# A change to a kernel

A Trainium2 kernel in Tile. Each change is traced through the code before it is run; then its result is given, and at the end why.

## The reference

~~~python
import jax, jax.numpy as jnp
from jax import lax
import numpy as np
D_MODEL = 1024
BATCH = 1
SEQ = 512
DEPTH = 2
CHUNK = 64
D_MIX = D_MODEL
GM_WIDTH = D_MIX // 2
GM_HEADS = 8
GM_HEAD_DIM = GM_WIDTH // GM_HEADS
GM_BLOCK = 128
SB_WIDTH = D_MIX - GM_WIDTH
SB_HEADS = 8
SB_HEAD_DIM = SB_WIDTH // SB_HEADS
SB_BLOCK = 128
IN_COLS = 2 * GM_WIDTH + 3 * SB_WIDTH
PEER_HEADS = 8
PEER_QUERY_DIM = 256
PEER_HALF = PEER_QUERY_DIM // 2
N_KEYS = 128
N_EXPERTS = N_KEYS * N_KEYS
PEER_TOPK = 16
PEER_BLOCK = 128
ADA_SCALE = 0.5
EPS = 1e-6
kernel_name = "hybrid_gmlp_stickbreaking_peer_adaln"
def rmsnorm(x, g):
    xf = x.astype(jnp.float32)
    y = xf * lax.rsqrt(jnp.mean(xf * xf, axis=-1, keepdims=True) + EPS)
    return (y * g.astype(jnp.float32)).astype(x.dtype)
def spatial_gating(u, v, ws, bs, v_gain):
    B, S, _ = v.shape
    pos_chunk = jnp.arange(GM_BLOCK) // CHUNK
    mask = pos_chunk[None, :] <= pos_chunk[:, None]
    w = jnp.where(mask[None], ws, jnp.zeros_like(ws))
    vh = v.reshape(B, S // GM_BLOCK, GM_BLOCK, GM_HEADS, GM_HEAD_DIM)
    vh = rmsnorm(vh, v_gain.reshape(GM_HEADS, GM_HEAD_DIM))
    z = jnp.einsum('hts,bnshc->bnthc', w, vh) + bs.T[None, None, :, :, None]
    return u * z.reshape(B, S, GM_WIDTH)
def stick_breaking(q, k, v):
    B, S, H, dh = q.shape
    scale = 1.0 / np.sqrt(dh)
    outs = []
    for i in range(S // SB_BLOCK):
        t0, t1 = i * SB_BLOCK, (i + 1) * SB_BLOCK
        qb, kb, vb = q[:, t0:t1], k[:, :t1], v[:, :t1]
        z = jnp.einsum('bthd,bshd->bhts', qb, kb).astype(jnp.float32) * scale
        t_idx = t0 + jnp.arange(SB_BLOCK)[:, None]
        s_idx = jnp.arange(t1)[None, :]
        causal = s_idx < t_idx
        log_beta = jax.nn.log_sigmoid(z)
        log_keep = jnp.where(causal, jax.nn.log_sigmoid(-z), 0.0)
        later = lax.cumsum(log_keep, axis=3, reverse=True) - log_keep
        a = jnp.where(causal, jnp.exp(log_beta + later), 0.0)
        outs.append(jnp.einsum('bhts,bshd->bthd', a.astype(vb.dtype), vb))
    return jnp.concatenate(outs, axis=1)
def mixer(h, w_in, gm_ws, gm_bs, gm_vnorm, out_norm_a, out_norm_b, w_out):
    B, S, _ = h.shape
    proj = h @ w_in
    a_u, a_v, sq, sk, sv = jnp.split(
        proj, [GM_WIDTH, 2 * GM_WIDTH, 2 * GM_WIDTH + SB_WIDTH, 2 * GM_WIDTH + 2 * SB_WIDTH], axis=-1)
    y_a = spatial_gating(jax.nn.gelu(a_u), jax.nn.gelu(a_v), gm_ws, gm_bs, gm_vnorm)
    hs = (B, S, SB_HEADS, SB_HEAD_DIM)
    y_b = stick_breaking(sq.reshape(hs), sk.reshape(hs), sv.reshape(hs)).reshape(B, S, SB_WIDTH)
    y = jnp.concatenate([rmsnorm(y_a, out_norm_a), rmsnorm(y_b, out_norm_b)], axis=-1)
    return y @ w_out
def peer_ffn(h, wq, k1, k2, u_tab, v_tab):
    B, S, D = h.shape
    hb = h.reshape((B * S) // PEER_BLOCK, PEER_BLOCK, D)
    def block(xb):
        q = (xb @ wq).reshape(PEER_BLOCK, PEER_HEADS, 2, PEER_HALF)
        s1 = jnp.einsum('phd,kd->phk', q[:, :, 0], k1).astype(jnp.float32)
        s2 = jnp.einsum('phd,kd->phk', q[:, :, 1], k2).astype(jnp.float32)
        v1, i1 = lax.top_k(s1, PEER_TOPK)
        v2, i2 = lax.top_k(s2, PEER_TOPK)
        cand = (v1[..., :, None] + v2[..., None, :]).reshape(PEER_BLOCK, PEER_HEADS, PEER_TOPK * PEER_TOPK)
        cand_id = (i1[..., :, None] * N_KEYS + i2[..., None, :]).reshape(PEER_BLOCK, PEER_HEADS, PEER_TOPK * PEER_TOPK)
        top_s, top_pos = lax.top_k(cand, PEER_TOPK)
        eid = jnp.take_along_axis(cand_id, top_pos, axis=-1)
        g = jax.nn.softmax(top_s, axis=-1)
        ue = u_tab[eid]
        ve = v_tab[eid]
        act = jax.nn.gelu(jnp.einsum('pd,phkd->phk', xb, ue))
        return jnp.einsum('phk,phkd->pd', g.astype(xb.dtype) * act, ve)
    return lax.map(block, hb).reshape(B, S, D)
def setup_inputs(seed: int = 0) -> dict:
    key = jax.random.key(seed)
    ks = jax.random.split(key, 20)
    f32 = jnp.float32
    nrm = lambda k, shape, s: jax.random.normal(k, shape, f32) * s
    L, D = DEPTH, D_MODEL
    return {
        "x": nrm(ks[0], (BATCH, SEQ, D), 1.0),
        "c": nrm(ks[1], (BATCH, D), 1.0),
        "ada_w": nrm(ks[2], (L, D, 6 * D), ADA_SCALE * D ** -0.5),
        "ada_b": nrm(ks[3], (L, 6 * D), 0.02),
        "norm_mix": 1.0 + nrm(ks[4], (L, D), 0.05),
        "norm_ffn": 1.0 + nrm(ks[5], (L, D), 0.05),
        "w_in": nrm(ks[6], (L, D, IN_COLS), D ** -0.5),
        "gm_ws": nrm(ks[7], (L, GM_HEADS, GM_BLOCK, GM_BLOCK), GM_BLOCK ** -0.5),
        "gm_bs": 1.0 + nrm(ks[8], (L, GM_HEADS, GM_BLOCK), 0.1),
        "gm_vnorm": 1.0 + nrm(ks[9], (L, GM_WIDTH), 0.05),
        "out_norm_a": 1.0 + nrm(ks[10], (L, GM_WIDTH), 0.05),
        "out_norm_b": 1.0 + nrm(ks[11], (L, SB_WIDTH), 0.05),
        "w_out": nrm(ks[12], (L, D_MIX, D), D_MIX ** -0.5),
        "peer_wq": nrm(ks[13], (L, D, PEER_HEADS * PEER_QUERY_DIM), D ** -0.5),
        "peer_k1": nrm(ks[14], (L, N_KEYS, PEER_HALF), PEER_HALF ** -0.5),
        "peer_k2": nrm(ks[15], (L, N_KEYS, PEER_HALF), PEER_HALF ** -0.5),
        "peer_u": nrm(ks[16], (L, N_EXPERTS, D), D ** -0.5),
        "peer_v": nrm(ks[17], (L, N_EXPERTS, D), PEER_HEADS ** -0.5),
        "final_norm": 1.0 + nrm(ks[18], (D,), 0.05),
    }
def reference(x, c, ada_w, ada_b, norm_mix, norm_ffn, w_in, gm_ws, gm_bs, gm_vnorm,
              out_norm_a, out_norm_b, w_out, peer_wq, peer_k1, peer_k2, peer_u, peer_v,
              final_norm):
    c_act = jax.nn.silu(c)
    for l in range(DEPTH):
        mod = c_act @ ada_w[l] + ada_b[l]
        sh1, sc1, g1, sh2, sc2, g2 = jnp.split(mod[:, None, :], 6, axis=-1)
        h = rmsnorm(x, norm_mix[l]) * (1.0 + sc1) + sh1
        x = x + g1 * mixer(h, w_in[l], gm_ws[l], gm_bs[l], gm_vnorm[l],
                           out_norm_a[l], out_norm_b[l], w_out[l])
        h = rmsnorm(x, norm_ffn[l]) * (1.0 + sc2) + sh2
        x = x + g2 * peer_ffn(h, peer_wq[l], peer_k1[l], peer_k2[l], peer_u[l], peer_v[l])
    return rmsnorm(x, final_norm)
_drawn_inputs = setup_inputs
def setup_inputs(seed=0):
    import zlib
    import numpy as np
    out = dict(_drawn_inputs(seed))
    spreads = {}
    factors = {'norm_ffn': 2.988, 'gm_vnorm': 4.664, 'out_norm_a': 3.31, 'out_norm_b': 3.27}
    for name, (base, spread) in spreads.items():
        noise = np.random.default_rng([zlib.crc32(name.encode()), seed]).standard_normal(out[name].shape)
        drawn = base * np.exp(spread * noise) if base else spread * noise
        out[name] = __import__('jax').numpy.asarray(drawn.astype(out[name].dtype))
    for name, factor in factors.items():
        out[name] = (out[name] * factor).astype(out[name].dtype)
    return out
~~~

## The kernel

This version passes the check below. Parts that the changes do not touch are left out, as marked.

~~~python
from contextlib import ExitStack
import numpy as np
import concourse.bass as bass
import concourse.tile as tile
from concourse import mybir
from concourse.masks import make_identity
from concourse._compat import with_exitstack
F32 = mybir.dt.float32
F32R = mybir.dt.float32r
F16 = mybir.dt.float16
BF16 = mybir.dt.bfloat16
I32 = mybir.dt.int32
U32 = mybir.dt.uint32
AF = mybir.ActivationFunctionType
OP = mybir.AluOpType
AX = mybir.AxisListType
PSUM = bass.MemoryType.PSUM
P = 128
L = 2
S = 512
D = 1024
KD = D // P
NTT = S // P
NDT = 3
ND = NDT * P
GT = 3
NH = 8
NK = 128
TOPK = 16
NEXP = NK * NK
EPS = 1e-6
UNIT = 16
NUNIT = NK // UNIT
CH = 2 * UNIT
RING = 3 * UNIT
TG = 16
TB = 512 // CH
GSC = 32768.0
NEG = -3.0e38
NB = [16 // (a + 1) for a in range(16)]
ST = [sum(NB[:a]) for a in range(16)]
NCAND = sum(NB)
PLAN = [((3,), 0, 0),
        ((-1, 4), None, 45), ((-2, 5), 1, 24),
        ((-3, 6), None, 45), ((-4, 7), 2, 24),
        ((-5, 8), None, 45), ((-6,), 3, 4),
        ((-7,), None, 34), ((-8,), None, 35)]
@with_exitstack
def trunk(ctx: ExitStack, tc: tile.TileContext, x, rows1, rows2, ada, w_qk, w_row, w_o, wq, kt, wst,
          vnorm, fnorm, ut, u_rows, v_rows, out):
    nc = tc.nc
    V, A, G, T = nc.vector, nc.scalar, nc.gpsimd, nc.tensor
    cp = ctx.enter_context(tc.tile_pool(name="const", bufs=1))
    st = ctx.enter_context(tc.tile_pool(name="stream", bufs=2))
    xs = cp.tile([P, NTT, D], F32, name="xs")
    for t in range(NTT):
        nc.sync.dma_start(out=xs[:, t], in_=x[t * P:(t + 1) * P, :])
    ident = cp.tile([P, P], F32, name="ident")
    make_identity(nc, ident)
    mhalf = cp.tile([P, 32], F32, name="mhalf")
    V.memset(mhalf, -0.5)
    identb = cp.tile([P, P], BF16, name="identb")
    V.tensor_copy(identb, ident)
    mneg = cp.tile([P, P], BF16, name="mneg")
    V.memset(mneg, 0.0)
    G.affine_select(mneg, mneg, pattern=[[1, P]], compare_op=OP.is_gt, fill=-1.0e30,
                    base=0, channel_multiplier=-1)
    tri0 = cp.tile([P, 2, P], F32, name="tri0")
    V.memset(tri0, -1.0)
    G.affine_select(tri0[:, 0], tri0[:, 0], pattern=[[-1, P]], compare_op=OP.is_ge, fill=0.0,
                    base=0, channel_multiplier=1)
    tri = cp.tile([P, 2, P], F32R, name="tri")
    V.tensor_copy(tri, tri0)
    cols1 = cp.tile([P, P], F32, name="cols1")
    cols2 = cp.tile([P, 40], F32, name="cols2")
    cact = cp.tile([P, KD], F32, name="cact")
    ones = cp.tile([P, 1], F32, name="ones")
    V.memset(ones, 1.0)
    modc = cp.tile([P, L, 48], F32, name="modc")
    def split(dst_hi, dst_lo, src, eng=A):
        if eng is A:
            A.activation(dst_hi, src, AF.Copy)
        else:
            V.tensor_copy(dst_hi, src)
        V.tensor_tensor(dst_lo, src, dst_hi.bitcast(F32), OP.subtract)
    def weights(src):
        raw = st.tile([P, D], F32, name="raw", bufs=3)
        nc.sync.dma_start(out=raw, in_=src)
        hi = st.tile([P, D], F32R, name="hi", bufs=2)
        lo = st.tile([P, D], F32R, name="lo", bufs=2)
        split(hi, lo, raw)
        return hi, lo
    def mm3(o, lh, ll, rh, rl, first, last):
        T.matmul(o, lh, rh, start=first, stop=False)
        T.matmul(o, lh, rl, start=False, stop=False)
        T.matmul(o, ll, rh, start=False, stop=last)
    def ahead(items, n=1):
        ready = []
        for i in range(len(items) + n):
            if i < len(items):
                ready.append(items[i][0]())
            if i >= n:
                items[i - n][1](ready.pop(0))
    def rsqrt_mean(dst, ss, n, w):
        ms = cp.tile([P, 32], F32, name="ms", bufs=2)
        V.tensor_scalar(ms[:, :w], ss, 1.0 / n, EPS, OP.mult, OP.add)
        G.tensor_tensor(dst, ms[:, :w], mhalf[:, :w], OP.pow)
    def col(l, j):
        return cols1[:, 96 + j * 16 + l * 8:96 + j * 16 + l * 8 + 8]
    xstat = [None] * NTT
    def stats(t, sink):
        ss = cp.tile([P, 1], F32, name="ss", bufs=4)
        A.activation(sink, xs[:, t], AF.Square, accum_out=ss)
        xstat[t] = cp.tile([P, 1], F32, name=f"rs{t}", bufs=2)
        rsqrt_mean(xstat[t], ss, D, 1)
    def normed(pool, ps, l, which, dst, after=None):
        sc = pool.tile([P, KD], F32, name="sc")
# ... lines 118 to 120 left out
        for t in [GT] + list(range(NDT)):
            xn = pool.tile([P, D], F32, name="xn", bufs=2)
            V.tensor_scalar_mul(xn, xs[:, t], xstat[t])
            for half in range(2):
                pt = ps.tile([P, 4, P], F32, name="b")
                tk = pool.tile([P, 4, P], F32, name="tk", bufs=2)
                for kk in range(4):
                    k = half * 4 + kk
                    T.transpose(pt[:, kk], xn[:, k * P:(k + 1) * P], ident)
                    A.activation(tk[:, kk], pt[:, kk], AF.Identity, scale=sc[:, k:k + 1],
                                 bias=m[:, 24 * which + k:24 * which + k + 1])
                hi, lo = dst(t, slice(half * 4, half * 4 + 4))
                split(hi, lo, tk, V)
                if after is not None:
                    after(t, half, tk)
    mod_todo = [(l, g, k) for l in range(L) for g in range(6) for k in range(KD)]
    mod_acc = [None]
    def mod_steps(pool, ps, n):
        for _ in range(min(n, len(mod_todo))):
            l, g, k = mod_todo.pop(0)
            aw = pool.tile([P, D], F32, name="aw", bufs=4)
            nc.sync.dma_start(out=aw, in_=ada[l, k * P:(k + 1) * P, g * D:(g + 1) * D])
            if k == 0:
                m = mod_acc[0] = pool.tile([P, D], F32, name="ma", bufs=2)
# ... lines 145 to 148 left out
            if k == KD - 1:
                pm = ps.tile([P, 512], F32, name="b")
                for i in range(KD):
                    T.matmul(pm[:, i:i + 1], m[:, i * P:(i + 1) * P], ones, start=True, stop=True)
                V.tensor_add(modc[:, l, g * 8:g * 8 + 8], pm[:, :8], cols1[:, l * 48 + g * 8:l * 48 + g * 8 + 8])
    def gate_rows(ps, tag, l, g):
        row = cp.tile([P, D], F32, name="grow")
        for half in range(2):
            pg = ps.tile([P, 512], F32, name=tag)
            for kk in range(4):
                c = 24 * g + 16 + half * 4 + kk
                T.transpose(pg[:, kk * P:(kk + 1) * P], modc[:, l, c:c + 1].to_broadcast([P, P]), ident)
            A.activation(row[:, half * 512:(half + 1) * 512], pg, AF.Copy)
        return row
    def residual(row, acc, t, half, tmp):
        sl = slice(half * 512, (half + 1) * 512)
        V.tensor_mul(tmp, acc, row[:, sl])
        V.tensor_add(xs[:, t, sl], xs[:, t, sl], tmp)
    PAIRS = [[(0, 3), (1, 3), (2, 3), (3, 3), (0, 0)], [(0, 1), (1, 1), (0, 2), (1, 2), (2, 2)]]
    SUMS = [[(0, 3, 3), (0, 2, 2), (0, 0, 1)], [(0, 0, 1), (2, 2, 4), (2, 0, 3)]]
    def mixer(l):
        with tc.tile_pool(name="mx", bufs=1) as mx:
            hh = mx.tile([P, KD, S], F32R, name="hh")
            hl = mx.tile([P, KD, S], F32R, name="hl")
            y = mx.tile([P, NTT, D], F32, name="y")
            qk = mx.tile([P, 8, S], F32, name="qk")
            u_, v_, vv = [mx.tile([P, NTT, 512], F32, name=f"uvw{g}") for g in range(3)]
            ws = mx.tile([P, NH, P], F32, name="ws")
            vnr = mx.tile([P, 512], F32, name="vnr")
            ssy = mx.tile([P, 2, NTT], F32, name="ssy")
            rsy = mx.tile([P, 2, NTT], F32, name="rsy")
            ssv = mx.tile([P, NTT, NH], F32, name="ssv")
            rsv = mx.tile([P, NTT, NH], F32, name="rsv")
            fill = (lambda ps, n: mod_steps(mx, ps, n)) if l == 0 else (lambda ps, n: None)
            def ynorm(ps, g):
                for t in range(NTT):
                    A.activation(mx.tile([P, 512], F32, name="tk", bufs=2), y[:, t, g * 512:(g + 1) * 512],
                                 AF.Square, accum_out=ssy[:, g, t:t + 1])
                rsqrt_mean(rsy[:, g], ssy[:, g], 512, NTT)
                for t in range(NTT):
                    V.tensor_scalar_mul(y[:, t, g * 512:(g + 1) * 512], y[:, t, g * 512:(g + 1) * 512],
                                        rsy[:, g, t:t + 1])
                for k in range(4 * g, 4 * g + 4):
                    pt = ps.tile([P, S], F32, name="b")
                    for t in range(NTT):
                        T.transpose(pt[:, t * P:(t + 1) * P], y[:, t, k * P:(k + 1) * P], ident)
                    tk = mx.tile([P, S], F32, name="tk", bufs=2)
                    A.activation(tk, pt, AF.Copy, scale=cols2[:, l * 8 + k:l * 8 + k + 1])
                    split(hh[:, k], hl[:, k], tk, V)
            with tc.tile_pool(name="pps", bufs=8, space=PSUM) as ps, tc.tile_pool(name="nm", bufs=1) as nm:
                if l == 0:
                    r1 = nm.tile([P, P], F32, name="r1")
                    nc.sync.dma_start(out=r1, in_=rows1)
                    r2 = nm.tile([40, P], F32, name="r2")
                    nc.sync.dma_start(out=r2, in_=rows2)
                    pc = ps.tile([P, 512], F32, name="b")
# ... lines 205 to 208 left out
                    ce = nm.tile([P, KD], F32, name="ce")
# ... lines 210 to 213 left out
                    for t in range(NTT):
                        stats(t, y[:, t])
                    fill(ps, 2 * KD)
                normed(nm, ps, l, 0, lambda t, ks: (hh[:, ks, t * P:(t + 1) * P], hl[:, ks, t * P:(t + 1) * P]))
                def qk_item(j):
                    def use(w):
                        wh, wl = w
                        pq = ps.tile([P, S], F32, name="b")
                        for k in range(KD):
                            sl = slice(k * P, (k + 1) * P)
                            mm3(pq, wh[:, sl], wl[:, sl], hh[:, k], hl[:, k], k == 0, k == KD - 1)
                        A.activation(qk[:, j], pq, AF.Copy, scale=0.125 if j < 4 else 1.0)
                        fill(ps, 2)
                    return lambda: weights(w_qk[l, j]), use
                def row_items(src, evict):
                    pr = {}
                    def item(kk):
                        def use(w):
                            wh, wl = [a.rearrange("p (a b) -> p a b", a=2) for a in w]
                            for t in range(NTT):
                                if kk == 0:
                                    pr[t] = ps.tile([P, 512], F32, name="b")
                                ts = slice(t * P, (t + 1) * P)
                                for i in range(2):
                                    k = 2 * kk + i
                                    mm3(pr[t], hh[:, k, ts], hl[:, k, ts], wh[:, i], wl[:, i],
                                        k == 0, k == KD - 1)
                                if kk == 3:
                                    evict(t, pr[t])
                            fill(ps, 2)
# ... lines 244 to 247 left out
                def evict_v(t, pr):
                    A.activation(v_[:, t], pr, AF.Gelu_apprx_tanh)
                    A.activation(vsq[:, t], v_[:, t], AF.Square)
                    V.tensor_reduce(ssv[:, t], vsq[:, t].rearrange("p (h c) -> p h c", c=64), AX.X, OP.add)
                def vnormed():
                    rsqrt_mean(rsv.rearrange("p t h -> p (t h)"), ssv.rearrange("p t h -> p (t h)"), 64, 32)
                    V.tensor_mul(vsq.rearrange(heads, c=64), v_.rearrange(heads, c=64),
                                 rsv[:, :, :, None].to_broadcast([P, NTT, NH, 64]))
                    V.tensor_mul(v_, vsq, vnr[:, None, :].to_broadcast([P, NTT, 512]))
# ... lines 257 to 264 left out
            with tc.tile_pool(name="at", bufs=4) as at, \
                    tc.tile_pool(name="mps", bufs=2, space=PSUM) as ps, \
                    tc.tile_pool(name="zps", bufs=3, space=PSUM) as zps:
                def gating(h):
                    pz = ps.tile([P, NTT, 64], F32, name="b")
                    hs = slice(h * 64, (h + 1) * 64)
                    T.matmul(pz, ws[:, h], v_[:, :, hs], start=True, stop=True)
                    V.scalar_tensor_tensor(y[:, :, hs], pz, cols2[:, 24 + l * 8 + h:25 + l * 8 + h],
                                           u_[:, :, hs], op0=OP.add, op1=OP.mult)
                zs, parts = {}, {}
                halves = [[at.tile([P, 6, P], F32R, name=f"s{p_}{i}", bufs=1) for p_ in "hl"] for i in range(3)]
                for pair in halves:
                    for half in pair:
                        V.memset(half[:, 5].bitcast(F32), 0.0)
                tc.keep_in_program_order(A.preload_act_table_set("natural_log_exp_and_others"))
                def logits(n):
                    p_, r = divmod(n // 2, 2)
                    rw_ = slice(r * 64, (r + 1) * 64)
                    blocks = PAIRS[n % 2]
                    z = zs[n] = zps.tile([P, 8, P], F32, name="z")
                    for b, (i, t) in enumerate(blocks):
                        T.matmul(z[:, b], qk[rw_, 4 + p_, i * P:(i + 1) * P], qk[rw_, p_, t * P:(t + 1) * P],
                                 start=b in (0, 4), stop=False, skip_group_check=True)
                    for b, (i, t) in enumerate(blocks):
                        if i == t:
                            T.matmul(z[:, b], identb, mneg, start=False, stop=False, skip_group_check=True)
                    zf = z[:, :5]
                    e = at.tile([P, 5, P], F32, name="e")
# ... lines 293 to 295 left out
                    V.scalar_tensor_tensor(e, zf, 0.0, e, op0=OP.max, op1=OP.add)
                    sh, sl = halves[n % 3]
                    split(sh[:, :5], sl[:, :5], e, V)
                    parts[n] = (e, sh, sl)
                def keep_sums(n):
                    z = zs[n]
                    e, sh, sl = parts[n]
                    blocks = PAIRS[n % 2]
                    for part in (sh, sl):
                        for o, n_, m in SUMS[n % 2]:
                            src = part[:, m:m + 1].to_broadcast([P, n_, P]) if n_ != 0 else part[:, m:6:5 - m]
                            T.matmul(z[:, o:o + (n_ or 2)], tri[:, 1], src, start=False, stop=False,
                                     skip_group_check=True)
                    for part in (sh, sl):
                        T.matmul(z[:, 0:4], tri[:, 0], part[:, 0:4], start=False, stop=False, skip_group_check=True)
                        T.matmul(z[:, 4:6], tri[:, 0], part[:, 4:6], start=False, stop=False, skip_group_check=True)
                    A.activation(e, z[:, :5], AF.Exp)
                def values(n):
                    e = parts[n][0]
                    h = n // 2
                    blocks = PAIRS[n % 2]
                    po = ps.tile([P, 2, 64], F32, name="b")
                    tiles = sorted({t for _, t in blocks})
                    for b, (i, t) in enumerate(blocks):
                        T.matmul(po[:, tiles.index(t)], e[:, b], vv[:, i, h * 64:(h + 1) * 64],
                                 start=i == 0, stop=i == t)
                    d = tiles[1] - tiles[0]
                    A.activation(y[:, tiles[0]:tiles[1] + 1:d, 512 + h * 64:512 + (h + 1) * 64], po, AF.Copy)
                NU = 2 * NH
                for n in range(NU + 3):
# ... lines 326 to 334 left out
                        values(n - 3)
                    if n < NU:
                        fill(ps, 1)
            with tc.tile_pool(name="ops", bufs=8, space=PSUM) as ps:
                po = {}
                def out_item(half, kk):
                    def use(w):
                        wh, wl = [a.rearrange("p (a b) -> p a b", a=2) for a in w]
                        for t in range(NTT):
                            if kk == 0:
                                po[t] = ps.tile([P, 512], F32, name="b")
                            ts = slice(t * P, (t + 1) * P)
                            for i in range(2):
                                k = 2 * kk + i
                                mm3(po[t], hh[:, k, ts], hl[:, k, ts], wh[:, i], wl[:, i], k == 0, k == KD - 1)
                            if kk == 3:
                                residual(row[0], po[t], t, half, mx.tile([P, 512], F32, name="tk", bufs=2))
                                if half == 1:
                                    stats(t, y[:, t])
                        if half == 0 and kk == 0:
                            ynorm(ps, 1)
                            row[0] = gate_rows(ps, "b", l, 0)
                        fill(ps, 3)
                    return lambda: weights(w_o[l, half, kk]), use
                row = [None]
                ahead([out_item(half, kk) for half in range(2) for kk in range(4)])
                fill(ps, len(mod_todo))
    def peer(l):
        with tc.tile_pool(name="pe", bufs=1) as pe, \
                tc.tile_pool(name="ups", bufs=2, space=PSUM) as ups:
            hh = pe.tile([P, KD, S], F32R, name="hh")
            hl = pe.tile([P, KD, S], F32R, name="hl")
            hrow = pe.tile([P, D], F32, name="hrow")
            ids = pe.tile([P, P], I32, name="ids")
            gg = pe.tile([P, P], F32, name="gg")
            i1t = pe.tile([P, ND], F16, name="i1t")
            i2t = pe.tile([P, ND], F16, name="i2t")
            gt = pe.tile([P, 2, ND], F16, name="gt")
            act = pe.tile([P, RING, ND], F32, name="act")
            def u_item(b):
                def use(w):
                    uh, ul = w
                    pu = ups.tile([P, 512], F32, name="u")
                    for k in range(KD):
                        sl = slice(k * P, (k + 1) * P)
                        mm3(pu[:, :ND], uh[:, sl], ul[:, sl], hh[:, k, :ND], hl[:, k, :ND], k == 0, k == KD - 1)
                    A.activation(act[:, b % RING], pu[:, :ND], AF.Gelu_apprx_tanh)
                return lambda: weights(ut[l, b]), use
            with tc.tile_pool(name="tk", bufs=1) as tk, \
                    tc.tile_pool(name="tps", bufs=6, space=PSUM) as ps:
                ktt = tk.tile([P, 2, P], F32, name="ktt")
                nc.scalar.dma_start(out=ktt, in_=kt[l])
                with tc.tile_pool(name="nm", bufs=1) as nm:
                    def dst(t, ks):
                        return hh[:, ks, t * P:(t + 1) * P], hl[:, ks, t * P:(t + 1) * P]
                    def back(t, half, src):
                        if t == GT:
                            ph = ps.tile([P, 512], F32, name="b")
                            for kk in range(4):
                                T.transpose(ph[:, kk * P:(kk + 1) * P], src[:, kk], ident)
                            A.activation(hrow[:, half * 512:(half + 1) * 512], ph, AF.Copy)
                    normed(nm, ps, l, 1, dst, back)
                order = [GT] + [t for t in range(NTT) if t != GT]
                vals = {t: tk.tile([P, 16, 16], F32, name=f"vals{t}") for t in order}
                idx = {t: tk.tile([P, 16, 16], U32, name=f"idx{t}") for t in order}
                qts = {}
                def q_item(j):
                    def use(w):
                        wh, wl = w
                        pq = ps.tile([P, S], F32, name="b")
                        for k in range(KD):
                            sl = slice(k * P, (k + 1) * P)
                            mm3(pq, wh[:, sl], wl[:, sl], hh[:, k], hl[:, k], k == 0, k == KD - 1)
                        qts[j] = tk.tile([P, S], F32, name="qt", bufs=5)
                        A.activation(qts[j], pq, AF.Copy)
                        if ranked:
                            best(*ranked.pop(0))
                        if j % 4 == 3:
                            ranked.extend((t, j - 3, score(t, j - 3)) for t in order)
                    return lambda: weights(wq[l, j]), use
                ranked = []
                def score(t, j0):
                    psc = ps.tile([P, 4, P], F32, name="b")
                    for jj in range(4):
                        T.matmul(psc[:, jj], qts[j0 + jj][:, t * P:(t + 1) * P], ktt[:, jj % 2],
                                 start=True, stop=True)
                    s = tk.tile([P, 4, P], F32, name="sco", bufs=4)
                    A.activation(s, psc, AF.Copy)
                    return s
                def best(t, j0, s):
                    for jj in range(4):
                        j = j0 + jj
                        V.max(vals[t][:, j, 0:8], s[:, jj])
                        V.max_index(idx[t][:, j, 0:8], vals[t][:, j, 0:8], s[:, jj])
                        V.match_replace(s[:, jj], vals[t][:, j, 0:8], s[:, jj], NEG)
                        V.max(vals[t][:, j, 8:16], s[:, jj])
                        V.max_index(idx[t][:, j, 8:16], vals[t][:, j, 8:16], s[:, jj])
                with tc.tile_pool(name="pk", bufs=1) as pk:
                    startc = pk.tile([P, 16], F16, name="startc")
                    stepc = pk.tile([P, 16], F16, name="stepc")
                    jc = pk.tile([P, 16], F16, name="jc")
                    G.iota(jc, pattern=[[1, 16]], base=0, channel_multiplier=0, allow_small_or_imprecise_dtypes=True)
                    for a in range(16):
                        V.memset(startc[:, a:a + 1], float(ST[a]))
                        V.memset(stepc[:, a:a + 1], float(ST[a] - ST[a - 1]) if a else 0.0)
                    def pick(t):
                        v4 = vals[t].rearrange("p (h e) k -> p h e k", e=2)
                        cand = pk.tile([P, NH, NCAND], F32, name="cand")
# ... lines 443 to 448 left out
                        top = pk.tile([P, NH, 16], F32, name="top")
                        pos = pk.tile([P, NH, 16], U32, name="pos")
# ... lines 451 to 457 left out
                        g = gg if t == GT else pk.tile([P, P], F32, name="g")
# ... lines 459 to 461 left out
                        zz = pk.tile([P, NH], F32, name="zz")
# ... lines 463 to 465 left out
                        idf = pk.tile([P, 16, 16], F16, name="idf")
                        V.tensor_copy(idf, idx[t])
                        dif = pk.tile([P, 16, 16], F16, name="dif")
# ... lines 469 to 471 left out
                        posf = pk.tile([P, NH, 16], F16, name="posf")
                        V.tensor_copy(posf, pos)
                        th = pk.tile([P, NH, 16, 16], F16, name="th")
                        pr = pk.tile([P, NH, 16, 16], F16, name="pr")
                        full = [P, NH, 16, 16]
                        def lookup(dst, tab):
                            V.tensor_tensor(pr, th, tab, OP.mult)
                            V.tensor_reduce(dst.rearrange("p (h k) -> p h k", k=16), pr, AX.X, OP.add)
                        f1 = pk.tile([P, P], F32, name="f1")
                        f2 = pk.tile([P, P], F32, name="f2")
# ... lines 482 to 485 left out
                        bp = pk.tile([P, P], F16, name="bp")
# ... lines 487 to 494 left out
                        else:
                            ts = slice(t * P, (t + 1) * P)
                            pt = ps.tile([P, 4, P], F32, name="b")
                            T.transpose(pt[:, 0], f1, ident)
                            T.transpose(pt[:, 1], f2, ident)
                            T.transpose(pt[:, 2], g, ident)
                            V.tensor_copy(i1t[:, ts], pt[:, 0])
                            V.tensor_copy(i2t[:, ts], pt[:, 1])
                            V.tensor_scalar_mul(gt[:, 0, ts], pt[:, 2], GSC)
                            V.scalar_tensor_tensor(gt[:, 1, ts], pt[:, 2], GSC, gt[:, 0, ts], op0=OP.mult,
                                                   op1=OP.subtract)
                    def u_after(b):
                        prep, use = u_item(b)
                        def also(w):
                            use(w)
                            if b % 8 == 0:
                                best(*ranked.pop(0))
                            if b % 8 == 1:
                                pick(order[b // 8])
                        return prep, also
                    items = [q_item(j) for j in range(16)]
                    for b in range(2 * UNIT):
                        items.append(u_after(b))
                    ahead(items)
            with tc.tile_pool(name="gp", bufs=1) as gp, \
                    tc.tile_pool(name="vps", bufs=1, space=PSUM) as vps:
                iot = gp.tile([P, P, TG], F16, name="iot")
                G.iota(iot, pattern=[[1, P], [0, TG]], base=0, channel_multiplier=0,
                       allow_small_or_imprecise_dtypes=True)
                gacc = gp.tile([P, D], F32, name="gacc")
                dots = gp.tile([P, P], F32, name="dots")
                wgt = gp.tile([P, P], F32, name="wgt")
                V.memset(gacc, 0.0)
                acc = {}
                for t in range(NDT):
                    for half in range(2):
                        acc[t, half] = vps.tile([P, 512], F32, name=f"acc{t}{half}")
                def onehots(c, tg):
                    ts = slice(tg * TG, (tg + 1) * TG)
                    oa = gp.tile([P, P, TG], F16, name="oa", bufs=2)
                    V.tensor_tensor(oa, iot, i2t[:, None, ts].to_broadcast([P, P, TG]), OP.is_equal)
                    m = gp.tile([P, CH, TG], F16, name="om", bufs=1)
                    V.tensor_tensor(m, iot[:, c * CH:(c + 1) * CH], i1t[:, None, ts].to_broadcast([P, CH, TG]),
                                    OP.is_equal)
                    ob = gp.tile([P, 2, CH, TG], F16, name="ob", bufs=2)
                    V.tensor_tensor(ob, m[:, None].to_broadcast([P, 2, CH, TG]),
                                    gt[:, :, None, ts].to_broadcast([P, 2, CH, TG]), OP.mult)
                    return c, tg, oa, ob
                def spread(c, tg, oa, ob):
                    pgs = []
                    for q in range(TG // TB):
                        pg = ups.tile([P, TB, CH], F32, name="u")
                        for i in range(TB):
                            tt = q * TB + i
                            T.matmul(pg[:, i], oa[:, :, tt], ob[:, 0, :, tt], start=True, stop=False)
                            T.matmul(pg[:, i], oa[:, :, tt], ob[:, 1, :, tt], start=False, stop=True)
                        pgs.append(pg)
                    return c, tg, pgs
                def weigh(c, tg, pgs):
                    for q, pg in enumerate(pgs):
                        t0 = tg * TG + q * TB
                        b0 = 0
                        while b0 < CH:
                            s0 = (c * CH + b0) % RING
                            n = min(CH - b0, RING - s0)
                            w = act[:, s0:s0 + n, t0:t0 + TB]
                            V.scalar_tensor_tensor(w, pg[:, :, b0:b0 + n].rearrange("p t i -> p i t"),
                                                   1.0 / GSC, w, op0=OP.mult, op1=OP.mult)
                            b0 += n
                def v_item(b):
                    def prep():
                        v = weights(v_rows[l * NEXP + b * P:l * NEXP + (b + 1) * P, :])
                        wh = gp.tile([P, ND], F32R, name="wh", bufs=2)
                        wl = gp.tile([P, ND], F32R, name="wl", bufs=2)
                        split(wh, wl, act[:, b % RING])
                        return v + (wh, wl)
                    def use(w):
                        vh, vl, wh, wl = w
                        for t in range(NDT):
                            ts = slice(t * P, (t + 1) * P)
                            for half in range(2):
                                sl = slice(half * 512, (half + 1) * 512)
                                mm3(acc[t, half], wh[:, ts], wl[:, ts], vh[:, sl], vl[:, sl], b == 0, b == NK - 1)
                    return prep, use
                def gather(n):
                    r = gp.tile([P, D], F32, name="grow_", bufs=3)
                    G.indirect_dma_start(out=r, out_offset=None, in_=u_rows if n < P else v_rows,
                                         in_offset=bass.IndirectOffsetOnAxis(ap=ids[:, n % P:n % P + 1], axis=0))
                    if n < P:
                        V.scalar_tensor_tensor(r, r, 1.0, hrow, op0=OP.mult, op1=OP.mult,
                                               accum_out=dots[:, n:n + 1])
                        if n == P - 1:
                            A.activation(wgt, dots, AF.Gelu_apprx_tanh)
                            V.tensor_mul(wgt, wgt, gg)
                    else:
                        V.scalar_tensor_tensor(gacc, r, wgt[:, n - P:n - P + 1], gacc, op0=OP.mult, op1=OP.add)
                left = list(range(2 * P))
                def phase(items, chunk, gathers):
                    groups = [] if chunk is None else [(chunk, tg) for tg in range(ND // TG)]
                    n = len(items)
                    ready, hot, done, gone = [], [], 0, 0
                    spreads = []
                    def group_step(more):
                        if spreads:
                            weigh(*spreads.pop(0))
                        fresh = onehots(*groups[done]) if more else None
                        if hot:
                            spreads.append(spread(*hot.pop(0)))
                        if fresh:
                            hot.append(fresh)
                    for i in range(n + 1):
                        if i < n:
                            ready.append(items[i][0]())
                        want = min(len(groups), (i + 1) * len(groups) // n)
                        while done < want:
                            group_step(True)
                            done += 1
                        if i == n:
                            while hot or spreads:
                                group_step(False)
                        if i >= 1:
                            items[i - 1][1](ready.pop(0))
                        want = (i + 1) * gathers // n
                        while gone < want and left:
                            gather(left.pop(0))
                            gone += 1
                def U(u):
                    return [u_item(b) for b in range(u * UNIT, (u + 1) * UNIT)]
                def W(u):
                    return [v_item(b) for b in range(u * UNIT, (u + 1) * UNIT)]
                def mix(a, b):
                    return [i for ab in zip(a, b) for i in ab]
                manual = ExitStack()
                manual.enter_context(tc.manual_schedule())
                for p_ in PLAN:
                    items = [(U if k > 0 else W)(abs(k) - 1) for k in p_[0]]
                    phase(mix(*items) if len(items) == 2 else items[0], p_[1], p_[2])
                while left:
                    gather(left.pop(0))
                manual.close()
                row = gate_rows(ups, "u", l, 1)
                for t in [GT] + list(range(NDT)):
                    for half in range(2):
                        src = gacc[:, half * 512:(half + 1) * 512] if t == GT else acc[t, half]
                        tmp = gp.tile([P, D], F32, name="grow_", bufs=3)
                        residual(row, src, t, half, tmp[:, :512])
                    stats(t, gp.tile([P, D], F32, name="grow_", bufs=3))
    for l in range(L):
        mixer(l)
        peer(l)
    with tc.tile_pool(name="fin", bufs=1) as fin:
        fr = fin.tile([P, D], F32, name="fr")
        nc.sync.dma_start(out=fr, in_=fnorm.to_broadcast([P, D]))
        for t in [GT] + list(range(NDT)):
            o = fin.tile([P, D], F32, name="o", bufs=4)
            V.scalar_tensor_tensor(o, xs[:, t], xstat[t], fr, op0=OP.mult, op1=OP.mult)
            nc.sync.dma_start(out=out[t * P:(t + 1) * P, :], in_=o)
def lay_out(x, c, ada_w, ada_b, norm_mix, norm_ffn, w_in, gm_ws, gm_bs, gm_vnorm, out_norm_a, out_norm_b,
            w_out, peer_wq, peer_k1, peer_k2, peer_u, peer_v, final_norm):
    a = {}
    def blocks(w, n):
        return w.reshape(L, KD, P, n, P).transpose(0, 3, 2, 1, 4).reshape(L, n, P, D)
    def rowblocks(w, n):
        return w.reshape(L, 4, 2, P, n, 512).transpose(0, 4, 1, 3, 2, 5).reshape(L, n, 4, P, D)
    a["x"] = x.reshape(S, D)
    a["rows1"] = np.concatenate([ada_b.reshape(96, P), norm_mix.reshape(16, P), norm_ffn.reshape(16, P)])
# ... lines 661 to 671 left out
    a["fnorm"] = final_norm.reshape(1, D)
    a["ut"] = peer_u.reshape(L, NK, NK, KD, P).transpose(0, 1, 4, 3, 2).reshape(L, NK, P, D)
    a["u_rows"] = peer_u.reshape(L * NEXP, D)
    a["v_rows"] = peer_v.reshape(L * NEXP, D)
    return {k: np.ascontiguousarray(v) for k, v in a.items()}
def kernel(**inputs):
    import concourse.bacc as bacc
    from concourse.bass_utils import run_bass_kernel_spmd
    nc = bacc.Bacc("TRN2", target_bir_lowering=False, num_devices=1)
    arrays = lay_out(**{k: np.asarray(v) for k, v in inputs.items()})
    args = [nc.dram_tensor(f"in_{k}", v.shape, mybir.dt.from_np(v.dtype), kind="ExternalInput").ap()
            for k, v in arrays.items()]
    out = nc.dram_tensor("out_0", (S, D), F32, kind="ExternalOutput").ap()
    with tile.TileContext(nc) as tc:
        trunk(tc, *args, out)
    r = run_bass_kernel_spmd(nc, [{f"in_{k}": v for k, v in arrays.items()}], core_ids=[0])
    return r.results[0]["out_0"].reshape(1, S, D)
~~~

## The check

Each version is built for the chip and then run in the instruction-level simulator with its race detector on. The run must end, and the outputs must be finite and agree with the reference within bounds. A version can fail by a data race, a semaphore race, a deadlock, NaN or inf, wrong values, a read of memory that it has not written, or a refusal by the build. The simulator fills memory that was never written with NaN and refuses most reads of bytes that still belong to an earlier tile. Tile gives a tile its slot at its first write; tiles of one tag take their slots in the order in which the code first writes them, while other ready work may be reordered; a deadlock over slots is found when the kernel is built.

## Change 1, to the kernel above

~~~diff
--- before.py
+++ after.py
@@ -40,6 +40,7 @@
 NB = [16 // (a + 1) for a in range(16)]
 ST = [sum(NB[:a]) for a in range(16)]
 NCAND = sum(NB)
+LOOK = 2
 PLAN = [((3,), 0, 0),
         ((-1, 4), None, 45), ((-2, 5), 1, 24),
         ((-3, 6), None, 45), ((-4, 7), 2, 24),
@@ -65,12 +66,13 @@
     V.memset(mneg, 0.0)
     G.affine_select(mneg, mneg, pattern=[[1, P]], compare_op=OP.is_gt, fill=-1.0e30,
                     base=0, channel_multiplier=-1)
-    tri0 = cp.tile([P, 2, P], F32, name="tri0")
-    V.memset(tri0, -1.0)
-    G.affine_select(tri0[:, 0], tri0[:, 0], pattern=[[-1, P]], compare_op=OP.is_ge, fill=0.0,
-                    base=0, channel_multiplier=1)
     tri = cp.tile([P, 2, P], F32R, name="tri")
-    V.tensor_copy(tri, tri0)
+    with tc.tile_pool(name="init", bufs=1) as ip:
+        tri0 = ip.tile([P, 2, P], F32, name="tri0")
+        V.memset(tri0, -1.0)
+        G.affine_select(tri0[:, 0], tri0[:, 0], pattern=[[-1, P]], compare_op=OP.is_ge, fill=0.0,
+                        base=0, channel_multiplier=1)
+        V.tensor_copy(tri, tri0)
     cols1 = cp.tile([P, P], F32, name="cols1")
     cols2 = cp.tile([P, 40], F32, name="cols2")
     cact = cp.tile([P, KD], F32, name="cact")
@@ -86,8 +88,8 @@
     def weights(src):
         raw = st.tile([P, D], F32, name="raw", bufs=3)
         nc.sync.dma_start(out=raw, in_=src)
-        hi = st.tile([P, D], F32R, name="hi", bufs=2)
-        lo = st.tile([P, D], F32R, name="lo", bufs=2)
+        hi = st.tile([P, D], F32R, name="hi", bufs=3)
+        lo = st.tile([P, D], F32R, name="lo", bufs=3)
         split(hi, lo, raw)
         return hi, lo
     def mm3(o, lh, ll, rh, rl, first, last):
@@ -151,8 +153,7 @@
                 for i in range(KD):
                     T.matmul(pm[:, i:i + 1], m[:, i * P:(i + 1) * P], ones, start=True, stop=True)
                 V.tensor_add(modc[:, l, g * 8:g * 8 + 8], pm[:, :8], cols1[:, l * 48 + g * 8:l * 48 + g * 8 + 8])
-    def gate_rows(ps, tag, l, g):
-        row = cp.tile([P, D], F32, name="grow")
+    def gate_rows(row, ps, tag, l, g):
         for half in range(2):
             pg = ps.tile([P, 512], F32, name=tag)
             for kk in range(4):
@@ -335,7 +336,7 @@
                         values(n - 3)
                     if n < NU:
                         fill(ps, 1)
-            with tc.tile_pool(name="ops", bufs=8, space=PSUM) as ps:
+            with tc.tile_pool(name="ops", bufs=8, space=PSUM) as ps, tc.tile_pool(name="rg", bufs=1) as rg:
                 po = {}
                 def out_item(half, kk):
                     def use(w):
@@ -353,7 +354,7 @@
                                     stats(t, y[:, t])
                         if half == 0 and kk == 0:
                             ynorm(ps, 1)
-                            row[0] = gate_rows(ps, "b", l, 0)
+                            row[0] = gate_rows(rg.tile([P, D], F32, name="grow"), ps, "b", l, 0)
                         fill(ps, 3)
                     return lambda: weights(w_o[l, half, kk]), use
                 row = [None]
@@ -405,7 +406,7 @@
                         for k in range(KD):
                             sl = slice(k * P, (k + 1) * P)
                             mm3(pq, wh[:, sl], wl[:, sl], hh[:, k], hl[:, k], k == 0, k == KD - 1)
-                        qts[j] = tk.tile([P, S], F32, name="qt", bufs=5)
+                        qts[j] = tk.tile([P, S], F32, name="qt", bufs=4)
                         A.activation(qts[j], pq, AF.Copy)
                         if ranked:
                             best(*ranked.pop(0))
@@ -563,19 +564,19 @@
                             b0 += n
                 def v_item(b):
                     def prep():
-                        v = weights(v_rows[l * NEXP + b * P:l * NEXP + (b + 1) * P, :])
-                        wh = gp.tile([P, ND], F32R, name="wh", bufs=2)
-                        wl = gp.tile([P, ND], F32R, name="wl", bufs=2)
-                        split(wh, wl, act[:, b % RING])
-                        return v + (wh, wl)
+                        return weights(v_rows[l * NEXP + b * P:l * NEXP + (b + 1) * P, :])
+                    def near():
+                        ks = slice(b % 2 * NDT, b % 2 * NDT + NDT)
+                        wh, wl = hh[:, ks, ND:], hl[:, ks, ND:]
+                        split(wh, wl, act[:, b % RING].rearrange("p (t c) -> p t c", c=P))
+                        return wh, wl
                     def use(w):
                         vh, vl, wh, wl = w
                         for t in range(NDT):
-                            ts = slice(t * P, (t + 1) * P)
                             for half in range(2):
                                 sl = slice(half * 512, (half + 1) * 512)
-                                mm3(acc[t, half], wh[:, ts], wl[:, ts], vh[:, sl], vl[:, sl], b == 0, b == NK - 1)
-                    return prep, use
+                                mm3(acc[t, half], wh[:, t], wl[:, t], vh[:, sl], vl[:, sl], b == 0, b == NK - 1)
+                    return prep, use, near
                 def gather(n):
                     r = gp.tile([P, D], F32, name="grow_", bufs=3)
                     G.indirect_dma_start(out=r, out_offset=None, in_=u_rows if n < P else v_rows,
@@ -592,7 +593,7 @@
                 def phase(items, chunk, gathers):
                     groups = [] if chunk is None else [(chunk, tg) for tg in range(ND // TG)]
                     n = len(items)
-                    ready, hot, done, gone = [], [], 0, 0
+                    ready, hot, done, gone, close = [], [], 0, 0, {}
                     spreads = []
                     def group_step(more):
                         if spreads:
@@ -602,22 +603,24 @@
                             spreads.append(spread(*hot.pop(0)))
                         if fresh:
                             hot.append(fresh)
-                    for i in range(n + 1):
-                        if i < n:
-                            ready.append(items[i][0]())
-                        want = min(len(groups), (i + 1) * len(groups) // n)
-                        while done < want:
-                            group_step(True)
-                            done += 1
-                        if i == n:
-                            while hot or spreads:
-                                group_step(False)
-                        if i >= 1:
-                            items[i - 1][1](ready.pop(0))
-                        want = (i + 1) * gathers // n
-                        while gone < want and left:
-                            gather(left.pop(0))
-                            gone += 1
+                    for i in range(-LOOK, n):
+                        if i >= 0:
+                            want = min(len(groups), (i + 1) * len(groups) // n)
+                            while done < want:
+                                group_step(True)
+                                done += 1
+                            want = (i + 1) * gathers // n
+                            while gone < want and left:
+                                gather(left.pop(0))
+                                gone += 1
+                        if i + LOOK < n:
+                            ready.append(items[i + LOOK][0]())
+                        if 0 <= i + 1 < n and len(items[i + 1]) > 2:
+                            close[i + 1] = items[i + 1][2]()
+                        if i >= 0:
+                            items[i][1](ready.pop(0) + close.get(i, ()))
+                    while hot or spreads:
+                        group_step(False)
                 def U(u):
                     return [u_item(b) for b in range(u * UNIT, (u + 1) * UNIT)]
                 def W(u):
@@ -632,7 +635,7 @@
                 while left:
                     gather(left.pop(0))
                 manual.close()
-                row = gate_rows(ups, "u", l, 1)
+                row = gate_rows(gp.tile([P, D], F32, name="grow_", bufs=3), ups, "u", l, 1)
                 for t in [GT] + list(range(NDT)):
                     for half in range(2):
                         src = gacc[:, half * 512:(half + 1) * 512] if t == GT else acc[t, half]
~~~

### Trace

1. Hunks in order.
 - `LOOK = 2`: a new constant.
 - `tri0` moves from pool `const` to a short-lived pool `init`; `tri` stays in `const`.
 - `weights`: tags `hi` and `lo` go from 2 to 3 slots (+8192 bytes per partition); `raw` stays at 3.
 - `gate_rows` takes `row` as an argument; the 4096-byte `grow` leaves `const`.
 - `mixer`: pool `rg` is opened beside `ops` and holds `grow`.
 - `qt`: 5 slots to 4.
 - `v_item`: tiles `wh`/`wl` are gone; `near` writes the halves into `hh[:, ks, ND:]` and `hl[:, ks, ND:]`.
 - `phase`: reordered, two preps ahead, `near` one ahead, flush after the last use.
 - `peer` tail: `row` becomes a `grow_` tile (3 slots).

2. `tri0`. V memset, G `affine_select` on half 0, then `V.tensor_copy(tri, tri0)`, all before the pool closes. Every later reader names `tri`. Reuse of the bytes by a later pool is ordered by the tile's release.

3. `hi`/`lo` slots. Trip i=-2 preps 0, i=-1 preps 1, i=0 preps 2 and then uses 0. At trip i, items i, i+1 and i+2 are live: three. Prep 3 at i=1 needs the slot of item 0, whose matmuls were written at i=0. At i=n-2 and n-1 there is no prep. A new phase starts with no live item. The `raw` slot for prep i+2 belonged to item i-1, already split. So each wait under `manual_schedule` points backward in code order; three slots suffice.

4. `ready` and `close`. Does the pop match? `ready` is appended in order 0, 1, 2… and popped once per trip from i=0. U gives `(hi, lo) + ()`, W gives `(vh, vl) + (wh, wl)`. `close[0]` is set at i=-1 and `close[n-1]` at i=n-2. `u_item` still returns two entries, `v_item` three, so `len(items[i + 1]) > 2` picks out W. `ahead` indexes only entries 0 and 1.

5. Does `near` see final `act` values? The ring has 48 slots.
 - Phase 0: U writes 32..47, chunk 0 weighs 0..31; the flush ends the phase.
 - Phase 1: W reads 0..15, U(48+j) writes slot j. W(j) is item 2j with `near` at trip 2j-1; U(48+j) writes at trip 2j+1, after the read.
 - Phase 2: chunk 1 covers blocks 32..63, slots 32..47 and 0..15; W reads 16..31, and U writes 16..31.
 - Phase 3: W and U on 32..47, weighed in phase 2.
 - Phase 4: chunk 2 on 16..47; W and U on 0..15.
 - Phase 5: W and U on 16..31, weighed.
 - Phase 6: chunk 3 on 0..31, W on 32..47. Phases 7 and 8: W on 0..15, then 16..31.
 No phase reads or overwrites a slot of its own chunk, so flushing after the last use is harmless, and the next `near(0)` comes after the flush.

6. Are `hh` columns 384..511 free? `q_item` reads all 512 columns, but its 16 items precede the phases. `u_item` reads `hh[:, k, :ND]`, columns 0..383. `hrow` is a separate tile. For even b `ks` is 0:3, for odd b 3:6, within KD = 8. `near(b+1)` writes the other triple from that read by use(b); `near(b+2)` comes after use(b) in code order, and Tile adds the matmul-to-write wait. All the bytes that use(b) reads were written by its `near`.

7. Shapes and dtypes of `near`. Source `act[:, b % RING]` becomes [128, 3, 128]; the destination is [128, 3, 128] F32R. `split` with A writes hi by activation and V writes lo; `normed` already splits into slices of these tiles and bitcasts them. `wh[:, t]` is [128, 128], dense along the row. Legal operands; the product and the `b == 0`/`b == NK - 1` flags are unchanged.

8. PSUM tag `u`, two slots, shared by `pg` and `pu`. With 32 items and 24 groups, `want` runs 0, 1, 2, 3, 3, 4… At i=2 pg0 is made; at i=3 pg0 is weighed, pg1 made, then U's `pu`; i=4 adds no group and is W; i=5 weighs pg1 before making pg2. So never two unevicted tiles when a third is asked for. With 16 items each trip has one or two steps, each weighing first. In the flush, a step weighs the old `pg` before `spread`. No cycle; `oa`/`ob` still hold at most two.

9. `qt` with 4 slots. j=3 writes the fourth, then `score` for all four t reads qts[0..3]. j=4 writes a fifth tile after those matmuls in code order. The `sco` tiles (4) drain at j=4..7 before the next scores. Only overlap shrinks.

10. `grow_` for `row`. It stays live over the tail, while `tmp`, `tmp` and the stats sink per t share the tag. If slots went strictly round, the sink would wait for `row`'s slot: a cycle? Slots come from a free pool. The printed `out_item` confirms it: po[0..3] stay live from kk=0 to kk=3, and `ynorm` plus `gate_rows` take six more `b` tiles from eight slots, which strict rotation could not give. Here two slots recycle, since each `tmp` dies in its `residual` and each sink in `stats`. Closed.

11. `rg`: `grow` is written by `gate_rows` at half 0, kk 0, and read from kk 3. `return row` remains. `at` is closed by then, so 4096 bytes fit.

12. Gathers. The counts add up to 45+24+45+24+45+4+34+35 = 256 = 2P, and `left` empties. `dots` is complete before the n = 127 gelu; order among gathers is unchanged.

13. Space, against about 208 KiB (212992) by the Trainium skill's SBUF page. `const` is now about 20320; `stream` 9 × 4096 = 36864.
 - Mixer l=0: four 16384 tiles, three 8192, `ws` 4096, `vnr` 2048, small 320, `tk` 4096, `aw` 16384, `ma` 8192 = 125248; `at` 10240 + 18432 = 28672. Sum 211104: fits by about 1,700.
 - Peer ranking: `pe` 114688, `tk` 25600, with `nm` 12320: 209792. With `pk`, printed tiles about 14016: 211488, fits by about 1500. `pick` is partly left out, so an unseen tile there cannot be counted; growth there is 8192-5120-2048 = 1024.
 - Peer phases: 171872 + 34816 = 206688, below before.

14. Weighing. No ordering, index or slot fault survived. The riskiest new access is the `near` write into `hh[:, ks, ND:]`, closed by `hh[:, k, :ND]` in `u_item`. The remaining doubt is the tight space in the ranking part of `peer`, where the cut of `qt` takes back most of the growth. The forecast is a pass.

Verdict before the run: it passes the check (chance of passing: 82 in 100).

### Result

The version passed the check.

## Why change 1 passed

A near version gave wrong values:

~~~text
output 0 (1, 512, 1024): relative error 1.807e-01 (under 2e-2 is asked for); farthest at (0, 329, 546): 1.7727572917938232 for -0.984377920627594
~~~

From that version to this one:

~~~diff
--- before.py
+++ after.py
@@ -565,9 +565,10 @@
                 def v_item(b):
                     def prep():
-                        v = weights(v_rows[l * NEXP + b * P:l * NEXP + (b + 1) * P, :])
+                        return weights(v_rows[l * NEXP + b * P:l * NEXP + (b + 1) * P, :])
+                    def near():
                         ks = slice(b % 2 * NDT, b % 2 * NDT + NDT)
                         wh, wl = hh[:, ks, ND:], hl[:, ks, ND:]
                         split(wh, wl, act[:, b % RING].rearrange("p (t c) -> p t c", c=P))
-                        return v + (wh, wl)
+                        return wh, wl
                     def use(w):
                         vh, vl, wh, wl = w
@@ -576,5 +577,5 @@
                                 sl = slice(half * 512, (half + 1) * 512)
                                 mm3(acc[t, half], wh[:, t], wl[:, t], vh[:, sl], vl[:, sl], b == 0, b == NK - 1)
-                    return prep, use
+                    return prep, use, near
                 def gather(n):
                     r = gp.tile([P, D], F32, name="grow_", bufs=3)
@@ -593,5 +594,5 @@
                     groups = [] if chunk is None else [(chunk, tg) for tg in range(ND // TG)]
                     n = len(items)
-                    ready, hot, done, gone = [], [], 0, 0
+                    ready, hot, done, gone, close = [], [], 0, 0, {}
                     spreads = []
                     def group_step(more):
@@ -603,20 +604,22 @@
                         if fresh:
                             hot.append(fresh)
-                    for i in range(n + LOOK):
-                        if i < n:
-                            ready.append(items[i][0]())
-                        want = min(len(groups), (i + 1) * len(groups) // n)
-                        while done < want:
-                            group_step(True)
-                            done += 1
-                        if i >= n:
-                            while hot or spreads:
-                                group_step(False)
-                        if i >= LOOK:
-                            items[i - LOOK][1](ready.pop(0))
-                        want = (i + 1) * gathers // n
-                        while gone < want and left:
-                            gather(left.pop(0))
-                            gone += 1
+                    for i in range(-LOOK, n):
+                        if i >= 0:
+                            want = min(len(groups), (i + 1) * len(groups) // n)
+                            while done < want:
+                                group_step(True)
+                                done += 1
+                            want = (i + 1) * gathers // n
+                            while gone < want and left:
+                                gather(left.pop(0))
+                                gone += 1
+                        if i + LOOK < n:
+                            ready.append(items[i + LOOK][0]())
+                        if 0 <= i + 1 < n and len(items[i + 1]) > 2:
+                            close[i + 1] = items[i + 1][2]()
+                        if i >= 0:
+                            items[i][1](ready.pop(0) + close.get(i, ()))
+                    while hot or spreads:
+                        group_step(False)
                 def U(u):
                     return [u_item(b) for b in range(u * UNIT, (u + 1) * UNIT)]
~~~

The most fragile place is the pair of column triples that `ks = slice(b % 2 * NDT, b % 2 * NDT + NDT)` picks in `hh` and `hl`. These are fixed bytes rather than rotating tiles, so Tile keeps each write and read in code order and the code alone decides which block's weights a matmul sees. The passing version calls `close[i + 1] = items[i + 1][2]()` just before item i is used. In a phase of W items only, that write goes to the other parity, and block b+2 is written one trip after block b was read.

The near version did the same split in `prep`, with `items[i][0]()` placed before `items[i - LOOK][1](ready.pop(0))`. With `LOOK = 2`, block b+2 overwrote block b's triple and then block b's matmuls ran. In the mixed phases W blocks lie two items apart, so only neighbours of opposite parity met and nothing was lost. In the three phases of W items only, `((-6,), 3, 4)`, `((-7,), None, 34)` and `((-8,), None, 35)`, the first 14 of 16 blocks used the weights of b+2: 42 of the 128 per layer.

That gives finite, ordered, wrong sums, as the message shows (1.807e-01). Its farthest point, token 329, lies in the 384 tokens that `acc` serves. The rule comes from the code.

On a chip. No chip run of this version is shown, and a pass in the simulator leaves that open.

The trace in hindsight. The forecast was right. Step 6 decided it: `near(b+1)` goes to the other triple and `near(b+2)` "comes after use(b) in code order", the order that the near version lacked. Steps 3 and 4 support it with the three live items and the `ready`/`close` pairing.



The pass settles for the build that the tight ranking space in step 13 fits, a sum that rested on a `pick` partly left out, and that the `grow_` and `qt` slots of steps 9 and 10 do not deadlock.

To carry over. When rotating tiles are replaced by fixed slices chosen by parity and the look-ahead is deepened, count how many blocks of one kind are written before the oldest is read, in the phases with a single kind of item too. Tile orders such accesses as the code writes them and does not give them fresh slots.
